# A change to a kernel

A Trainium2 kernel in raw Bass. Each change is traced through the code before it is run; then its result is given, and at the end why.

## The inputs

From the reference program:

~~~python
D_MODEL = 1024
BATCH = 1
SEQ = 256
DEPTH = 2
N_MIXERS = 2
N_RET_LAYERS = (DEPTH + 1) // 2
N_CONV_LAYERS = DEPTH // 2
RET_HEADS = D_MODEL // 256
RET_QK_DIM = D_MODEL // RET_HEADS
RET_V_DIM = 2 * D_MODEL // RET_HEADS
RET_CHUNK = 128
ROPE_BASE = 10000.0
CONV_WIDTH = 31
FF_DIM = 7 * D_MODEL // 2
N_EXPERTS = 8
TOP_K = 2
EPS = 1e-6
kernel_name = "hybrid_retention_conformer_moe"
_drawn_inputs = setup_inputs
def setup_inputs(seed: int = 0) -> dict:
    key = jax.random.key(seed)
    ks = jax.random.split(key, 20)
    f32 = jnp.float32
    D, F, E = D_MODEL, FF_DIM, N_EXPERTS
    ret_in = 2 * RET_HEADS * RET_QK_DIM + 2 * RET_HEADS * RET_V_DIM
    ret_v = RET_HEADS * RET_V_DIM
    def nrm(k, shape, fan_in):
        return jax.random.normal(k, shape, f32) * (fan_in ** -0.5)
    def gain(k, shape):
        return 1.0 + 0.02 * jax.random.normal(k, shape, f32)
    def bias(k, shape):
        return 0.02 * jax.random.normal(k, shape, f32)
    return {
        "x": jax.random.normal(ks[0], (BATCH, SEQ, D), f32),
        "positions": jnp.broadcast_to(jnp.arange(SEQ, dtype=jnp.int32)[None, :], (BATCH, SEQ)),
        "norm_mix_g": gain(ks[1], (DEPTH, D)),
        "norm_ffn_g": gain(ks[2], (DEPTH, D)),
        "final_norm_g": gain(ks[3], (D,)),
        "ret_w_in": nrm(ks[4], (N_RET_LAYERS, D, ret_in), D),
        "ret_w_out": nrm(ks[5], (N_RET_LAYERS, ret_v, D), ret_v),
        "conv_w_pw1": nrm(ks[6], (N_CONV_LAYERS, D, 2 * D), D),
        "conv_b_pw1": bias(ks[7], (N_CONV_LAYERS, 2 * D)),
        "conv_w_dw": nrm(ks[8], (N_CONV_LAYERS, CONV_WIDTH, D), CONV_WIDTH),
        "conv_b_dw": bias(ks[9], (N_CONV_LAYERS, D)),
        "conv_ln_g": gain(ks[10], (N_CONV_LAYERS, D)),
        "conv_ln_b": bias(ks[11], (N_CONV_LAYERS, D)),
        "conv_w_pw2": nrm(ks[12], (N_CONV_LAYERS, D, D), D),
        "conv_b_pw2": bias(ks[13], (N_CONV_LAYERS, D)),
        "ffn_w_gu": nrm(ks[14], (N_RET_LAYERS, D, 2 * F), D),
        "ffn_w_down": nrm(ks[15], (N_RET_LAYERS, F, D), F),
        "moe_w_router": nrm(ks[16], (N_CONV_LAYERS, D, E), D),
        "moe_w_gu": nrm(ks[17], (N_CONV_LAYERS, E, D, 2 * F), D),
        "moe_w_down": nrm(ks[18], (N_CONV_LAYERS, E, F, D), F),
    }
def setup_inputs(seed=0):
    import zlib
    import numpy as np
    out = dict(_drawn_inputs(seed))
    spreads = {}
    factors = {'final_norm_g': 9.07,
     'conv_b_pw1': 3.942,
     'conv_ln_g': 2.844,
     'conv_ln_b': 6.661,
     'conv_b_pw2': 4.827}
    for name, (base, spread) in spreads.items():
        noise = np.random.default_rng([zlib.crc32(name.encode()), seed]).standard_normal(out[name].shape)
        drawn = base * np.exp(spread * noise) if base else spread * noise
        out[name] = __import__('jax').numpy.asarray(drawn.astype(out[name].dtype))
    for name, factor in factors.items():
        out[name] = (out[name] * factor).astype(out[name].dtype)
    return out
~~~

## The kernel

This version passes the check below. Parts that the changes do not touch are left out, as marked.

~~~python
import numpy as np
import concourse.bass as bass
from concourse import mybir
from contextlib import ExitStack
SEQ, D, P = 256, 1024, 128
TILES = SEQ // P
HEADS, DQK, DV = 4, 256, 512
FF, NE = 3584, 8
TAPS = 31
EPS = 1e-6
BANK = 512
DC = D // P
# ... lines 13 to 22 left out
FULL, HALF_FULL = 1, 2
FEW, WIDE = 3, 4
MOE_BLOCKS = STEPS * STEP_BLOCKS
HALF = P // 2
VECTOR_CHUNKS = 5
QUARTER = D // 4
SOLO, MAINS, SIDE = 3, 4, 7
# ... lines 30 to 32 left out
def trunk(nc, x, positions, norm_mix_g, norm_ffn_g, final_norm_g, ret_w_in, ret_w_out, conv_w_pw1,
          conv_b_pw1, conv_w_dw, conv_b_dw, conv_ln_g, conv_ln_b, conv_w_pw2, conv_b_pw2, ffn_w_gu,
          ffn_w_down, moe_w_router, moe_w_gu, moe_w_down, c_mats, c_freq, c_decay, c_route, out):
    f32, f32r, i32 = mybir.dt.float32, mybir.dt.float32r, mybir.dt.int32
    ALU, ACT, AX = mybir.AluOpType, mybir.ActivationFunctionType, mybir.AxisListType
    ctx = ExitStack()
    with ctx:
        ctx.enter_context(nc.allow_non_contiguous_dma(reason="small vectors"))
        cursor = [(nc.sbuf_base + 63) // 64 * 64]
        def at(name, shape, dt, where=None):
            size = int(np.prod(shape[1:])) * 4
            off = cursor[0] if where is None else where
            if where is None:
                cursor[0] += (size + 63) // 64 * 64
            assert off + size <= nc.sbuf_usable_end, (name, off + size)
            return nc.alloc_sbuf_tensor_at(name, shape, dt, offset=off)
# ... lines 49 to 60 left out
        ident, earlier, ones, iota, fold, share = (mats[:, i, :] for i in range(6))
# ... lines 62 to 67 left out
        rstd = at("rstd", [P, 2], f32)
# ... lines 69 to 86 left out
        S = at("S", [P, 2, 384], f32, r_at + 8192)
# ... lines 88 to 101 left out
        conv_at = stage_at + 16384
# ... lines 103 to 109 left out
        warm = at("warm", [P, 2], f32, conv_at + 16384 + 9152 + 12288)
        diag = at("diag", [P, 8, P], f32, stage_at + 8192)
        zh = at("zh", [P, TILES, D], f32r, conv_at)
        zl = at("zl", [P, TILES, D], f32r, conv_at + 8192)
        hT32 = at("hT32", [P, DC, SEQ], f32, conv_at + 16384)
        m_at = conv_at + 24576
        yh = at("yh", [P, 2, D], f32r, m_at)
        yl = at("yl", [P, 2, D], f32r, m_at + 8192)
        onehot = at("onehot", [P, TILES, 2 * P], f32r, m_at + 16384)
        onehotT = at("onehotT", [P, 2, SEQ], f32r, m_at + 18432)
        identr = at("identr", [P, P], f32r, m_at + 20480)
        wr = at("wr", [P, DC, NE], f32, m_at + 20992)
        route = at("route", [P, NE * NE + 2 * NE], f32, m_at + 26048)
        perm = at("perm", [P, NE, NE], f32, m_at + 20992)
        sorted4 = at("sorted4", [P, 4, NE], f32, m_at + 21504)
        lg = at("lg", [P, TILES, NE], f32, m_at + 21504)
        srt = at("srt", [P, TILES, 8], f32, m_at + 21568)
        lgT = at("lgT", [NE, SEQ], f32, m_at + 21632)
        w64 = at("w64", [P, 2, TILES, 64], f32, m_at + 21632)
        rk = at("rk", [P, 8, TILES, NE], f32, m_at + 22656)
        tot = at("tot", [P, 4], f32, m_at + 23168)
        comb = at("comb", [P, TILES, NE + 1], f32, m_at + 23232)
        plan = at("plan", [P, 3, NE + 1], i32, m_at + 23360)
# ... lines 133 to 138 stand in the diff
        side_onehot = at("side_onehot", [P, TILES, 2 * P], f32r, gains_at + 4096)
        side_onehotT = at("side_onehotT", [P, 2, SEQ], f32r, gains_at + 6144)
        X = [xx[:, :, 0, :], xx[:, :, 1, :], xb0, xb1]
        bank = [ctx.enter_context(nc.psum_tensor(f"bank{i}", [P, BANK], f32)) for i in range(8)]
        def sem(name):
            return ctx.enter_context(nc.semaphore(name))
# ... lines 145 to 148 left out
        L = {n: sem(f"ld_{n}") for n in ("x0", "x1", "pos", "gain0", "gain1", "gain2", "gain3", "gain4", "mats", "ident",
# ... lines 150 to 205 left out
        zl_done = sem("zl_done")
# ... lines 207 to 215 left out
        gather2_ps = sem("gather2_ps")
# ... lines 217 to 219 left out
        onehot_done = sem("onehot_done")
        gather_ps = sem("gather_ps")
        xeh_done = sem("xeh_done")
# ... lines 223 to 228 stand in the diff
        wr_done = sem("wr_done")
        lgT_ps = sem("lgT_ps")
        lgT_done = sem("lgT_done")
# ... lines 232 to 264 left out
        SCAT_SIDE = [bank[6], bank[7], bank[1], bank[3]]
# ... lines 266 to 274 left out
        def _(sp):
# ... lines 276 to 286 left out
            for n in range(12):
                for half in range(2):
                    load(2 * n + half, cols(ret_w_in[0], half, n * BANK))
                if n == 0:
                    sp.dma_start(posi[:, :], positions[0].rearrange("(t p) -> p t", p=P)).then_inc(L["pos"], 16)
                    sp.dma_start(freq[:, :], c_freq.partition_broadcast(P)).then_inc(L["freq"], 16)
                    for i, w in enumerate((conv_b_dw, conv_ln_g, conv_ln_b)):
                        sp.dma_start(small[i * DC:(i + 1) * DC, :], w[0].rearrange("(c p) -> c p", p=P)).then_inc(L["small"], 16)
                    sp.dma_start(small[3 * DC:5 * DC, :], conv_b_pw1[0].rearrange("(c p) -> c p", p=P)).then_inc(L["small"], 16)
                    sp.dma_start(small[5 * DC:6 * DC, :], norm_ffn_g[1].rearrange("(c p) -> c p", p=P)).then_inc(L["small"], 16)
# ... lines 297 to 375 left out
        def _(pool):
# ... lines 377 to 380 left out
            def root(k):
                for t in range(TILES):
                    pool.wait_ge(ms_done, 2 * k + t + 1)
                    nc.gpsimd.tensor_tensor(rstd[:, t:t + 1], ms[:, t:t + 1], mhalf[:, 0:1], ALU.pow).then_inc(rstd_done, 1)
# ... lines 385 to 390 left out
            root(2)
            nc.gpsimd.memset(uT[:, :, 0:PAD], 0.0).then_inc(pad_set, 1)
            nc.gpsimd.memset(zeros[:, :].bitcast(f32), 0.0).then_inc(moe_set, 1)
# ... lines 394 to 399 stand in the diff
            nc.gpsimd.memset(plan[:, 0:2, 0:1], 0).then_inc(moe_set, 1)
            pool.wait_ge(var_sb, 1)
            nc.gpsimd.tensor_tensor(lnv[:, 1, :], lnv[:, 0, :], mhalf[:, 0:2], ALU.pow).then_inc(lnr_done, 1)
            root(3)
            def build_onehot(dst, place):
                for h in range(2):
                    for n in range(2 * TILES):
                        at_ = n % 2 * P + h * HALF
# ... lines 408 to 418 stand in the diff
        def _(act):
            seq = [0]
            def own(ins):
                seq[0] += 1
                ins.then_inc(act_seq, 1)
                act.wait_ge(act_seq, seq[0])
            act.dma_start(mats[:, 0, :], c_mats[:, 0, :]).then_inc(L["ident"], 16)
# ... lines 426 to 439 left out
            def hi(base, six=0):
# ... lines 441 to 443 left out
                nc.scalar.activation(whi[base % SPLIT][:, :], raw[base % RAW][:, :], ACT.Copy).then_inc(hi_done, 1)
            def xh_evac(k, tiles=range(TILES)):
                for t in tiles:
                    for q in range(2):
                        act.wait_ge(zT_done, 4 * k + 2 * t + q + 1)
                        nc.scalar.activation(xh[:, 4 * q:4 * q + 4, t, :],
                                             bank[2 * t + q][:, :].rearrange("p (c n) -> p c n", c=4),
                                             ACT.Copy).then_inc(xh_done, 1)
# ... lines 452 to 466 left out
            for n in range(1, 12):
                hi(2 * n)
                hi(2 * n + 1)
                if n == 1:
                    act.wait_ge(small_ps, 1)
                    nc.scalar.activation(smallT[:, :], bank[4][:, 256:304], ACT.Copy).then_inc(small_sb, 1)
                    nc.scalar.activation(wdwT[:, :], bank[4][:, 0:248], ACT.Copy).then_inc(small_sb, 1)
# ... lines 474 to 481 left out
            for h in range(HEADS):
                act.wait_ge(qkT_done, 2 * h + 1)
                nc.scalar.activation(qT[:, 2 * h:2 * h + 2, :], bank[QKT[2 * h]][:, :].rearrange("p (c n) -> p c n", c=2),
                                     ACT.Copy).then_inc(qTc, 1)
            def gate(h):
                for t in range(TILES):
                    act.wait_ge(o_free, 2 * h + t + 1)
                    act.wait_ge(gr_rstd, h + 1)
                    nc.scalar.activation(o[:, h, t, :], o[:, h, t, :], ACT.Copy,
                                         scale=gr[:, 1, 2 * h + t:2 * h + t + 1]).then_inc(gated, 1)
            def oTh_evac(h):
                for t in range(TILES):
                    act.wait_ge(oT_ps, 2 * h + t + 1)
                    nc.scalar.activation(oTh[:, 4 * h:4 * h + 4, t * P:(t + 1) * P],
                                         bank[6 + t][:, :].rearrange("p (c n) -> p c n", c=4), ACT.Copy).then_inc(oTh_done, 1)
# ... lines 497 to 569 left out
            def gate_sigmoid(q):
                act.wait_ge(pe_done, B_PW1 + 2 * q + 2)
                for m in range(2):
                    c = 2 * q + m
                    nc.scalar.activation(sig[:, c % 4, :], bank[pw1_bank(q) + 2 + m][:, 0:SEQ], ACT.Sigmoid,
                                         bias=smallT[:, 4 * DC + c:4 * DC + c + 1]).then_inc(sig_done, 1)
# ... lines 576 to 583 left out
            def build(m):
# ... lines 585 to 587 left out
                nc.scalar.activation(diag[:, m % 8, :], ident, ACT.Copy,
                                     scale=wdwT[:, k * DC + c:k * DC + c + 1]).then_inc(diag_done, 1)
# ... lines 590 to 610 left out
            for t in range(TILES):
                act.wait_ge(lnr_done, 1)
                nc.scalar.activation(diag[:, t, :], ident, ACT.Copy, scale=lnv[:, 1, t:t + 1]).then_inc(lnd_done, 1)
            for c in range(DC):
                act.wait_ge(yn_done, c + 1)
                own(nc.scalar.activation(y[:, c, :], y[:, c, :], ACT.Silu, bias=smallT[:, 2 * DC + c:2 * DC + c + 1],
                                         scale=smallT[:, DC + c:DC + c + 1]))
                nc.scalar.activation(xh[:, c, :, :], y[:, c, :].rearrange("p (t n) -> p t n", t=TILES), ACT.Copy).then_inc(vh_done, 1)
            hi(B_PW2 + 3)
            hi(B_MOE)
            for t in range(TILES):
# ... lines 622 to 624 left out
                nc.scalar.activation(hT32[:, 0:4, t * P:(t + 1) * P],
                                     bank[2 * t][:, :].rearrange("p (c n) -> p c n", c=4), ACT.Copy).then_inc(hT32_done, 1)
            squares(3, (1,))
            for t in range(TILES):
                act.wait_ge(lgT_ps, t + 1)
                nc.scalar.activation(lgT[:, t * P:(t + 1) * P], bank[4 + t][0:NE, 0:P], ACT.Copy).then_inc(lgT_done, 1)
            for t in range(TILES):
                act.wait_ge(z_done, 12 + 2 * t + 2)
                act.wait_ge(rstd_done, 6 + t + 1)
                nc.scalar.activation(zh[:, t, :], z[:, t, :], ACT.Copy, scale=rstd[:, t:t + 1]).then_inc(zh_done, 1)
            nc.scalar.activation(identr[:, :], ident, ACT.Copy).then_inc(zh_done, 1)
            act.wait_ge(lg_max, 1)
            nc.scalar.activation(rk[:, 0, :, :], rk[:, 7, :, :], ACT.Exp).then_inc(ex_done, 1)
            def xh_gathered(e):
                for q in range(2):
                    act.wait_ge(gather_ps, 2 * e + q + 1)
                    nc.scalar.activation(xh[:, 4 * q:4 * q + 4, 0, :], bank[q][:, :].rearrange("p (c n) -> p c n", c=4),
                                         ACT.Copy).then_inc(xeh_done, 1)
            def xh_gathered2(n):
                act.wait_ge(gather2_ps, n + 1)
# ... lines 645 to 648 left out
            def ohT_evac(e, tiles):
                act.wait_ge(ohT_ps, e + 1)
                nc.scalar.activation(onehotT[:, 0:tiles, :],
                                     bank[6][:, 0:tiles * SEQ].rearrange("p (s n) -> p s n", s=tiles),
                                     ACT.Copy).then_inc(ohT_done, 1)
            def y_hi(used):
                act.wait_ge(pe_done, used)
                for n in range(2):
                    nc.scalar.activation(yh[:, 0, n * BANK:(n + 1) * BANK], DOWN[0][n][:, :], ACT.Copy).then_inc(yh_done, 1)
# ... lines 658 to 684 left out
            def gate_out(s, before):
# ... lines 686 to 688 left out
                nc.scalar.activation(gate_in, bank[0][:, :], ACT.Copy).then_inc(silu_done, 1)
            def up_out(before):
                act.wait_ge(pe_done, before)
                nc.scalar.activation(up_in, bank[2][:, :], ACT.Copy).then_inc(hid_done, 1)
# ... lines 693 to 696 left out
            def hidT_hi(s):
                act.wait_ge(hid_done, 2 * s)
                nc.scalar.activation(hT[:, :, 0, HALF:P], hidT, ACT.Copy).then_inc(hTh_done, 1)
# ... lines 700 to 723 left out
            def side_gate(s, before, block, six, count):
                act.wait_ge(pe_done, before)
                act.wait_ge(hid_done, 2 * s)
                nc.scalar.activation(sgate[:, 1, :], bank[1][:, :], ACT.Copy).then_inc(gate1_out, 1)
# ... lines 728 to 755 left out
            def side_y_hi():
                act.wait_ge(side_done, 1)
                act.wait_ge(tile1_free, 2 * MAINS)
                for n in range(2):
                    nc.scalar.activation(yh[:, 0, n * BANK:(n + 1) * BANK], SIDE_DOWN[0][n][:, :], ACT.Copy).then_inc(yh_done, 1)
                nc.scalar.activation(yh[:, 1, :], acc[:, :], ACT.Copy).then_inc(side_yh_done, 1)
            def main_round(i, kind):
# ... lines 763 to 766 left out
                with act.If(i > 0):
                    act.wait_ge(ohT_ps, i + SOLO + 1)
                    nc.scalar.activation(onehotT[:, 0, :], bank[3][:, 0:SEQ], ACT.Copy).then_inc(ohT_done, 1)
# ... lines 770 to 785 left out
                with act.Else():
                    if kind == FEW:
                        hidT_hi(s + 8)
                    else:
                        hTh_evac(s + 8, 1)
            def next_main(i, kind):
                six, s = ROUND * i, S_MAIN + ROUND * i
# ... lines 793 to 798 stand in the diff
                with act.If(need < 1):
                    expert_few(e)
                with act.Else():
                    with act.If(need > 1):
                        expert(e, 2)
                    with act.Else():
# ... lines 805 to 820 left out
            with act.Else():
# ... lines 822 to 825 left out
            nc.scalar.activation(onehotT[:, 0, :], bank[5][:, 0:SEQ], ACT.Copy).then_inc(ohT_done, 1)
            act.wait_ge(side_ohT_ps, 1)
            nc.scalar.activation(side_onehotT[:, :, :], bank[4][:, :].rearrange("p (s n) -> p s n", s=2),
                                 ACT.Copy).then_inc(side_ohT_done, 1)
            act.wait_ge(side_gather_ps, 1)
            for q in range(4):
                for t, xb in enumerate((xb0, xb1)):
                    nc.scalar.activation(xb[:, 2 * q:2 * q + 2, 0:P], SIDE_ROWS[q][:, :, t, :],
                                         ACT.Copy).then_inc(side_xh_done, 1)
# ... lines 835 to 860 left out
        def _(dve):
            seq = [0]
            def own(ins):
                seq[0] += 1
                ins.then_inc(dve_seq, 1)
                dve.wait_ge(dve_seq, seq[0])
            def lo(base, six=0):
                dve.wait_ge(hi_done, base + 1 + 6 * six)
                nc.vector.tensor_tensor(wlo[base % SPLIT][:, :], raw[base % RAW][:, :],
                                        whi[base % SPLIT][:, :].bitcast(f32), ALU.subtract).then_inc(lo_done, 1)
            def mean_square(k, t):
                dve.wait_ge(ss_done, 2 * k + t + 1)
                nc.vector.tensor_scalar(ms[:, t:t + 1], ss[:, t:t + 1], 1.0 / D, EPS, ALU.mult, ALU.add).then_inc(ms_done, 1)
            def normalise(k, t, halves=(0, 1)):
                dve.wait_ge(L[f"gain{k}"], 16)
                dve.wait_ge(rstd_done, 2 * k + t + 1)
                for h in halves:
                    cols = slice(h * BANK, (h + 1) * BANK)
                    nc.vector.scalar_tensor_tensor(z[:, t, cols], res[:, t, cols], rstd[:, t:t + 1],
                                                   gains[:, k % 2, cols], ALU.mult, ALU.mult).then_inc(z_done, 1)
# ... lines 881 to 886 left out
            def xl_evac(k, tiles=range(TILES)):
                for t in tiles:
                    for q in range(2):
                        dve.wait_ge(xh_done, 4 * k + 2 * t + q + 1)
                        nc.vector.tensor_tensor(xl[:, 4 * q:4 * q + 4, t, :],
                                                bank[2 * t + q][:, :].rearrange("p (c n) -> p c n", c=4),
                                                xh[:, 4 * q:4 * q + 4, t, :].bitcast(f32),
                                                ALU.subtract).then_inc(xl_done, 1)
            def normalise_first(t):
                dve.wait_ge(gain_ps, 1)
                dve.wait_ge(rstd_done, t + 1)
                for h in range(2):
                    cols = slice(h * BANK, (h + 1) * BANK)
                    nc.vector.scalar_tensor_tensor(z[:, t, cols], res[:, t, cols], rstd[:, t:t + 1],
                                                   bank[4 + h][:, :], ALU.mult, ALU.mult).then_inc(z_done, 1)
# ... lines 902 to 928 left out
            nc.vector.tensor_scalar(ang[:, 1, :, :], ang[:, 2, :, :], -1.0, float(np.pi / 2), ALU.mult,
                                    ALU.add).then_inc(ang_done, 1)
# ... lines 931 to 962 left out
            def decayed(h):
# ... lines 964 to 966 left out
                nc.vector.tensor_tensor(S[:, h % 2, :], bank[6 + h % 2][:, 0:384], decay[:, h, :], ALU.mult).then_inc(s_sb, 1)
            def head(h):
                for t in range(TILES):
# ... lines 970 to 974 left out
                    if t == TILES - 1:
                        nc.vector.tensor_scalar(gr[:, 0, 2 * h:2 * h + 2], mv[:, 2 * h:2 * h + 2, 1], EPS, None,
                                                ALU.add).then_inc(gr_var, 1)
                for t in range(TILES):
                    m = 2 * h + t
                    nc.vector.scalar_tensor_tensor(o[:, h, t, :], bank[OB[h] + t][:, :], mv[:, m, 0:1], sg[:, h, t, :],
                                                   ALU.subtract, ALU.mult).then_inc(o_free, 1)
            def oTl_evac(h):
                for t in range(TILES):
                    dve.wait_ge(oTh_done, 2 * h + t + 1)
                    nc.vector.tensor_tensor(oTl[:, 4 * h:4 * h + 4, t * P:(t + 1) * P],
                                            bank[6 + t][:, :].rearrange("p (c n) -> p c n", c=4),
                                            oTh[:, 4 * h:4 * h + 4, t * P:(t + 1) * P].bitcast(f32),
                                            ALU.subtract).then_inc(oTl_done, 1)
# ... lines 989 to 1103 left out
            def tap(c, k):
# ... lines 1105 to 1109 left out
                if k == 0:
                    ins = nc.vector.tensor_scalar(y[:, c, :], uT[:, c, 0:SEQ], w, smallT[:, c:c + 1], ALU.mult, ALU.add)
                else:
                    ins = nc.vector.scalar_tensor_tensor(y[:, c, :], uT[:, c, k:k + SEQ], w, y[:, c, :], ALU.mult, ALU.add)
# ... lines 1114 to 1228 left out
            for t in range(TILES):
                place = rk[:, 5, t, :]
# ... lines 1231 to 1235 left out
            def first_onehot(tile):
                for h in range(2):
                    for t in range(TILES):
                        at_ = tile * P + h * HALF
# ... lines 1240 to 1243 left out
            for t in range(TILES):
                dve.wait_ge(zh_done, t + 1)
                nc.vector.scalar_tensor_tensor(zl[:, t, :], z[:, t, :], rstd[:, t:t + 1], zh[:, t, :].bitcast(f32),
                                               ALU.mult, ALU.subtract).then_inc(zl_done, 1)
            first_onehot(1).then_inc(onehot_done, 1)
# ... lines 1249 to 1253 left out
            nc.vector.tensor_tensor(plan[:, 0, 1:2], planf[:, 0, 0:1], planf[:, 2, 0:1], ALU.add).then_inc(plan_done, 1)
# ... lines 1255 to 1271 left out
            def later_slots():
# ... lines 1273 to 1279 left out
                for t in range(TILES):
                    place = sorted4[:, t, 1:NE]
# ... lines 1282 to 1285 left out
                last.then_inc(slots_done, 1)
            ahead = w64[:, 0, 0, :].rearrange("p (a b) -> p a b", a=NE)
            def later_plan():
# ... lines 1289 to 1293 left out
                nc.vector.tensor_tensor(plan[:, 0, 2:NE + 1], planf[:, 0, 1:NE], planf[:, 2, 1:NE], ALU.add).then_inc(order_done, 1)
# ... lines 1295 to 1303 left out
            def xl_gathered(e):
                for q in range(2):
                    dve.wait_ge(xeh_done, 2 * e + q + 1)
                    nc.vector.tensor_tensor(xl[:, 4 * q:4 * q + 4, 0, :], bank[q][:, :].rearrange("p (c n) -> p c n", c=4),
                                                   xh[:, 4 * q:4 * q + 4, 0, :].bitcast(f32), ALU.subtract).then_inc(xel_done, 1)
# ... lines 1309 to 1315 left out
            def y_lo(e):
                for n in range(2):
                    dve.wait_ge(yh_done, 2 * e + n + 1)
                    cols = slice(n * BANK, (n + 1) * BANK)
                    nc.vector.tensor_tensor(yl[:, 0, cols], DOWN[0][n][:, :], yh[:, 0, cols].bitcast(f32),
                                            ALU.subtract).then_inc(yl_done, 1)
# ... lines 1322 to 1360 left out
            def hidT_product(s):
                dve.wait_ge(hT_ps, 2 * s + 2)
                dve.wait_ge(silu_done, 2 * s + 2)
                nc.vector.tensor_tensor(hidT, bank[2][:, 0:2 * P].rearrange("p (c n) -> p c n", c=4), gateT,
                                        ALU.mult).then_inc(hid_done, 1)
            def hidT_lo(s):
                dve.wait_ge(hTh_done, s)
                nc.vector.tensor_tensor(hT[:, :, 0, P:P + HALF], hidT, hT[:, :, 0, HALF:P].bitcast(f32),
                                        ALU.subtract).then_inc(hTl_done, 1)
# ... lines 1370 to 1425 left out
            def side_y_lo():
                for n in range(2):
                    dve.wait_ge(yh_done, 2 * SIDE + n + 1)
                    cols = slice(n * BANK, (n + 1) * BANK)
                    nc.vector.tensor_tensor(yl[:, 0, cols], SIDE_DOWN[0][n][:, :], yh[:, 0, cols].bitcast(f32),
                                            ALU.subtract).then_inc(yl_done, 1)
                dve.wait_ge(side_yh_done, 1)
                nc.vector.tensor_tensor(yl[:, 1, :], acc[:, :], yh[:, 1, :].bitcast(f32), ALU.subtract).then_inc(side_yl_done, 1)
            def main_round(i, kind):
# ... lines 1435 to 1438 left out
                def second_tile():
                    with dve.If(i < 1):
                        side_sum(2 * i + 1, True)
                    with dve.Else():
# ... lines 1443 to 1447 left out
                    step_of(B_MAIN + 28, s + 5 + j, kind, kind, six + j)
                with dve.If(i < MAINS - 1):
                    end_of(s + 8, kind, B_MAIN + 48, six)
# ... lines 1451 to 1461 stand in the diff
                with dve.If(need < 1):
                    expert_few(e)
                with dve.Else():
                    with dve.If(need > 1):
                        expert(e, 2)
                    with dve.Else():
# ... lines 1468 to 1481 left out
            with dve.Else():
# ... lines 1483 to 1524 left out
        def _(pe):
# ... lines 1526 to 1533 left out
            def columns_lo(base, dst, half, t, kind, closing=True):
                for c in range(4):
                    kc, wl = 4 * half + c, wlo[base % SPLIT][:, c * BANK:(c + 1) * BANK]
                    both = X[t][:, kc, HALF:HALF + P] if kind == HALF_FULL else X[t][:, kc, 0:P]
# ... lines 1538 to 1604 left out
            def rows_lo(base, first_chunk, stop, t, kind, down=DOWN):
                for c in range(2):
                    kc = first_chunk + c
                    for n in range(2):
                        wl, dst = wlo[base % SPLIT][:, c * D + n * BANK:c * D + (n + 1) * BANK], down[t][n][:, :]
                        both = hTmix[:, kc, t, :] if kind == HALF_FULL else hTh[:, kc, t, :]
# ... lines 1611 to 1642 left out
            pe.wait_ge(L["ident"], 16)
            turn(0)
            for n in range(3):
# ... lines 1646 to 1649 left out
                if n == 0:
# ... lines 1651 to 1655 left out
                    nc.tensor.transpose(bank[4][:, 256:304], small[:, :], ident[0:48, 0:48]).then_inc(small_ps, 1)
# ... lines 1657 to 1911 left out
            def gather(tile, banks=None, rows_of=onehot, halfway=None):
                for c in range(DC):
                    dst = (banks or bank[2 * tile:2 * tile + 2])[c // 4][:, c % 4 * P:(c % 4 + 1) * P]
                    for t in range(TILES):
                        where = rows_of[:, t, tile * P:(tile + 1) * P]
                        nc.tensor.matmul(dst, zh[:, t, c * P:(c + 1) * P], where, start=t == 0, stop=False)
                        last = nc.tensor.matmul(dst, zl[:, t, c * P:(c + 1) * P], where, start=False, stop=t == TILES - 1)
                    if c == 3 and halfway is not None:
                        last.then_inc(halfway, 1)
                return last
            def first_gather():
                pe.wait_ge(moe_set, 5)
                for n in range(2):
                    nc.tensor.matmul(bank[n][:, :], zeros[:, 0:P], zeros[:, :], start=True, stop=False)
                pe.wait_ge(onehot0_done, 1)
                for part, final in ((zh, False), (zl, True)):
                    if final:
                        pe.wait_ge(zl_done, 2)
                    for c in range(DC):
                        for t in range(TILES):
                            last = nc.tensor.matmul(bank[c // 4][:, c % 4 * P:(c % 4 + 1) * P], part[:, t, c * P:(c + 1) * P],
# ... lines 1933 to 1945 stand in the diff
                    for t in range(TILES):
                        last = nc.tensor.matmul(dst[:, s * SEQ + t * P:s * SEQ + (t + 1) * P],
                                                rows_of[:, t, s * P:(s + 1) * P], identr[:, :], start=True, stop=True)
                return last
            def scatter(e, tiles, banks=SCAT, back=onehotT, halves=(0, 1)):
                for n in halves:
                    cols = slice(n * BANK, (n + 1) * BANK)
                    pe.wait_ge(yl_done, 2 * e + n + 1)
                    for t in range(TILES):
                        for s in range(tiles):
                            dst, where = banks[2 * t + n][:, :], back[:, s, t * P:(t + 1) * P]
# ... lines 1957 to 1959 left out
            def scatter_before(e):
# ... lines 1961 to 1963 left out
                with pe.Else():
                    scatter(e, 1)
            def gates_first(tile, six, rows_ready=None):
                for half in range(2):
                    if rows_ready is not None:
# ... lines 1969 to 1973 left out
                return last
            def expert(e, need):
                six, done = STEPS * e, STEPS * e + STEPS
# ... lines 1977 to 1983 stand in the diff
                    pe.wait_ge(yl_done, 2 * e + 1)
                    scatter_before(e)
                with pe.If(need > 1):
# ... lines 1987 to 1991 left out
                gate_turn(done, ident, need)
# ... lines 1993 to 1995 left out
                with pe.Else():
                    onehot_turn(1).then_inc(ohT_ps, 1)
                for n in range(2):
                    nc.tensor.matmul(DOWN[0][n][:, :], zeros[:, 0:P], zeros[:, :], start=True, stop=False)
                with pe.If(need > 1):
                    pe.wait_ge(ohT_done, e + 1)
                    for n in range(2):
                        nc.tensor.matmul(DOWN[1][n][:, :], zeros[:, 0:P], zeros[:, :], start=True, stop=False)
                expert_turn(done, need)
                with pe.Fori(0, STEPS - 1) as i:
# ... lines 2006 to 2012 left out
                    pe.wait_ge(hTl_done, done + 1 + i)
                    expert_rows(B_MOE + 8, 0, False, need, six + i)
                    expert_rows(B_MOE + 9, 2, False, need, six + i)
# ... lines 2016 to 2023 stand in the diff
            pe.wait_ge(zh_done, 3)
            first_gather()
            pe.wait_ge(plan_done, 1)
# ... lines 2027 to 2031 left out
            def main_columns(base, dst, half, need, six):
# ... lines 2033 to 2035 left out
                with pe.Else():
# ... lines 2037 to 2066 left out
            def side_products(base, s, need, need_main, six, free, turned=SOLO + 1):
# ... lines 2068 to 2078 left out
                for half in range(2):
# ... lines 2080 to 2085 left out
                    if half == 0:
                        pe.wait_ge(gate1_out, free)
                        with pe.If(need > 2):
                            nc.tensor.matmul(bank[1][:, :], ident, sgate[:, 1, :], start=True, stop=True).then_inc(gate1_ps, 1)
                        with pe.Else():
                            nc.tensor.matmul(bank[1][:, :], fold, sgate[:, 1, :], start=True, stop=True).then_inc(gate1_ps, 1)
            def side_turn(s, need):
# ... lines 2093 to 2095 left out
                with pe.Else():
                    chunk_turn(1, HALF_FULL)
                chunk_turn(0, FULL).then_inc(hT_ps, 2)
            def side_rows(base, need, six, blocks=(0, 1)):
                for r in blocks:
# ... lines 2101 to 2105 left out
                    with pe.Else():
# ... lines 2107 to 2110 left out
            def clear(banks):
                for dst in banks:
                    nc.tensor.matmul(dst[:, :], zeros[:, 0:P], zeros[:, :], start=True, stop=False)
            need = need_of(pe, SOLO)
            pe.wait_ge(xel_done, 2 * SOLO + 2)
            main_gates(B_MAIN, need, 0)
            pe.wait_ge(yl_done, 2 * SOLO + 1)
            scatter_before(SOLO)
# ... lines 2119 to 2124 stand in the diff
            main_turn(S_MAIN, need)
            side_gather().then_inc(side_gather_ps, 1)
            pe.wait_ge(ohT_done, SOLO + 1)
            pe.wait_ge(side_ohT_done, 1)
            clear(DOWN[0])
            side_need = need_of(pe, SIDE)
            for i in range(MAINS):
                six, s = ROUND * i, S_MAIN + ROUND * i
                need = need_of(pe, i + SOLO)
                with pe.Fori(0, 2) as j:
# ... lines 2135 to 2140 stand in the diff
                main_rows(B_MAIN + 20, 0, False, need, six)
                main_rows(B_MAIN + 21, 2, False, need, six)
                side_turn(s + 3, side_need)
# ... lines 2144 to 2154 left out
                main_turn(s + 4, need)
                with pe.Fori(0, 3) as j:
                    main_step(B_MAIN + 28, s + 5 + j, need, six + j)
# ... lines 2158 to 2165 stand in the diff
                    side_turn(s + 8, side_need)
                    pe.wait_ge(xel_done, 2 * (i + SOLO) + 4)
                    next_need = need_of(pe, i + SOLO + 1)
# ... lines 2169 to 2180 left out
                else:
                    pe.wait_ge(side_yl_done, 1)
                    scatter(SIDE, 2, SCAT_SIDE, side_onehotT)
# ... lines 2184 to 2186 left out
            pe.wait_ge(res_done, 2 * SIDE + 8)
# ... lines 2188 to 2204 left out
        same = np.where(rel >= 0, np.exp(np.maximum(rel, 0) * lg[h]), 0.0)
# ... lines 2206 to 2228 left out
~~~

## The check

Each version is built for the chip and then run in the instruction-level simulator with its race detector on. The run must end, and the outputs must be finite and agree with the reference within bounds. A version can fail by a data race, a semaphore race, a deadlock, NaN or inf, wrong values, a read of memory that it has not written, or a refusal by the build. The simulator fills memory that was never written with NaN and refuses most reads of bytes that still belong to an earlier tile.

## Change 1, to the kernel above

~~~diff
--- before.py
+++ after.py
@@ -133,6 +133,22 @@
         planf = at("planf", [P, 6, NE], f32, m_at + 23488)
         slot = at("slot", [P, NE, 2 * TILES, 2], f32, m_at + 23680)
         zeros = at("zeros", [P, BANK], f32r, m_at + 24000)
+        z_rows = nc.dram_tensor("z_rows", (SEQ + 1, D), f32, kind="Internal").ap()
+        table = nc.dram_tensor("slot_table", (2 * NE * P, 1), f32, kind="Internal").ap()
+        by_slot = table.rearrange("(p n) o -> p (n o)", p=P)
+        xg = at("xg", [P, 4, D], f32, conv_at)
+        fill = at("fill", [P, 2 * NE], f32, m_at + 21248)
+        token = at("token", [P, 3], f32, m_at + 21312)
+        row_of = at("row_of", [P, NE, 2], i32, m_at + 21376)
+        mark = at("mark", [P, TILES, NE], f32, m_at + 21632)
+        twice = at("twice", [P, NE], f32, m_at + 21696)
+        both = at("both", [P, TILES], f32, m_at + 21760)
+        cell = at("cell", [P, 2, TILES], f32, m_at + 21824)
+        second = at("second", [P, 2, TILES], f32, m_at + 21888)
+        address = at("address", [P, 2, TILES], i32, m_at + 21952)
+        doubled = at("doubled", [P, NE, 2], f32, m_at + 22016)
+        low = at("low", [P, NE, 2], f32, m_at + 22080)
+        folded = at("folded", [P, NE, 2], f32, m_at + 22144)
         xb0 = at("xb0", [P, DC, 2 * P], f32r, conv_at + 16384)
         xb1 = at("xb1", [P, DC, 2 * P], f32r, z_at)
         acc = at("acc", [P, D], f32, m_at + 12288)
@@ -223,6 +239,17 @@
         xel_done = sem("xel_done")
         xel2_done = sem("xel2_done")
         slots_done = sem("slots_done")
+        fill_set = sem("fill_set")
+        table_set = sem("table_set")
+        address_done = sem("address_done")
+        table_done = sem("table_done")
+        table_read = sem("table_read")
+        pool_seq = sem("pool_seq")
+        zn_done = sem("zn_done")
+        z_stored = sem("z_stored")
+        rows_in = sem("rows_in")
+        rows2_in = sem("rows2_in")
+        side_rows_in = sem("side_rows_in")
         gate1_out = sem("gate1_out")
         gate1_ps = sem("gate1_ps")
         onehot0_done = sem("onehot0_done")
@@ -394,6 +421,7 @@
             nc.gpsimd.memset(onehotT[:, :, :].bitcast(f32), 0.0).then_inc(moe_set, 1)
             nc.gpsimd.memset(comb[:, :, 0:1], 0.0).then_inc(moe_set, 1)
             nc.gpsimd.memset(rk[:, 5, 0, :], 0.0).then_inc(moe_set, 1)
+            nc.gpsimd.memset(fill[:, :], float(SEQ)).then_inc(fill_set, 1)
             nc.gpsimd.memset(tot[:, 0:1], 0.0).then_inc(yh_done, 2)
             nc.gpsimd.memset(tot[:, 1:2], 0.0).then_inc(yl_done, 2)
             nc.gpsimd.memset(tot[:, 2:3], 0.0).then_inc(scat_ps, 2)
@@ -408,11 +436,43 @@
                         last = nc.gpsimd.tensor_scalar(dst[:, n // 2, at_:at_ + HALF], iota[:, h * HALF:(h + 1) * HALF],
                                                        slot[:, place, n, h:h + 1], None, ALU.is_equal)
                 return last
-            pool.wait_ge(slots_done, 1)
+            def own(ins, n):
+                ins.then_inc(pool_seq, 1)
+                pool.wait_ge(pool_seq, n)
+            pool.wait_ge(fill_set, 1)
+            nc.gpsimd.dma_start(by_slot, fill[:, :]).then_inc(table_set, 16)
+            nc.gpsimd.dma_start(z_rows[SEQ:SEQ + 1, :].rearrange("o (a n) -> (o a) n", a=2),
+                                zeros[0:2, :].bitcast(f32)).then_inc(table_set, 16)
+            pool.wait_ge(table_set, 32)
+            pool.wait_ge(address_done, 1)
+            for k in range(2):
+                for t in range(TILES):
+                    nc.gpsimd.indirect_dma_start(out=table, out_offset=bass.IndirectOffsetOnAxis(ap=address[:, k, t:t + 1], axis=0),
+                                                 in_=token[:, t:t + 1], in_offset=None).then_inc(table_done, 16)
+            pool.wait_ge(table_done, 64)
+            flat = [a[:, :, :].rearrange("p e t -> p (e t)") for a in (low, folded, doubled, row_of)]
+            nc.gpsimd.dma_start(flat[0], by_slot).then_inc(table_read, 16)
+            for h in range(2):
+                nc.gpsimd.dma_start(flat[1][h * HALF:(h + 1) * HALF, :], by_slot[0:HALF, :]).then_inc(table_read, 16)
+            pool.wait_ge(table_read, 48)
+            own(nc.gpsimd.tensor_tensor(flat[1], flat[1], flat[0], ALU.subtract), 1)
+            own(nc.gpsimd.tensor_tensor(flat[1], flat[1], flat[2], ALU.mult), 2)
+            own(nc.gpsimd.tensor_tensor(flat[0], flat[0], flat[1], ALU.add), 3)
+            own(nc.gpsimd.tensor_copy(flat[3], flat[0]), 4)
+            def fetch(buffer, place, tile):
+                return nc.gpsimd.indirect_dma_start(
+                    out=xg[:, buffer, :], out_offset=None, in_=z_rows,
+                    in_offset=bass.IndirectOffsetOnAxis(ap=row_of[:, place, tile:tile + 1], axis=0))
+            pool.wait_ge(z_stored, 32)
             for place in range(1, SIDE):
                 pool.wait_ge(ohT_ps, place)
+                fetch(0, place, 0).then_inc(rows_in, 16)
+                if place < SOLO:
+                    fetch(1, place, 1).then_inc(rows2_in, 16)
                 build_onehot(onehot, place).then_inc(onehot_done, 1)
                 if place == 1:
+                    for t in range(2):
+                        fetch(2 + t, SIDE, t).then_inc(side_rows_in, 16)
                     build_onehot(side_onehot, SIDE).then_inc(side_onehot_done, 1)
             root(4)
         @block.scalar
@@ -793,6 +853,12 @@
                 begin(B_MAIN + 52, s + 9, kind, six)
             hi(B_MOE + 1)
             xh_gathered(0)
+            act.wait_ge(zl_done, 2)
+            for t in range(TILES):
+                nc.scalar.activation(z[:, t, :], z[:, t, :], ACT.Copy, scale=rstd[:, t:t + 1]).then_inc(zn_done, 1)
+            act.wait_ge(zn_done, 2)
+            for t in range(TILES):
+                act.dma_start(z_rows[t * P:(t + 1) * P, :], z[:, t, :]).then_inc(z_stored, 16)
             act.wait_ge(plan_done, 1)
             with act.Fori(0, SOLO) as e:
                 need = need_of(act, e)
@@ -1451,11 +1517,31 @@
                 with dve.Else():
                     end_of(s + 8, kind, None, six)
                     accumulate(SIDE, SCAT_SIDE, NE)
+            def row_addresses():
+                ranks = sorted4[:, 0:TILES, :]
+                nc.vector.tensor_scalar(doubled[:, :, 0], sorted4[:, 2, :], HALF + 0.5, None, ALU.is_lt)
+                nc.vector.tensor_scalar(doubled[:, :, 1], sorted4[:, 2, :], P + HALF + 0.5, None, ALU.is_lt)
+                nc.vector.tensor_scalar(twice[:, :], iota[:, 0:NE], 2.0, 1.0, ALU.mult, ALU.add)
+                nc.vector.reduce_sum(token[:, 2:3], earlier, AX.X)
+                own(nc.vector.tensor_scalar(mark[:, :, :], ranks, 0.5, None, ALU.is_gt))
+                own(nc.vector.tensor_tensor(mark[:, :, :], mark[:, :, :],
+                                            twice[:, :].unsqueeze(1).to_broadcast([P, TILES, NE]), ALU.mult))
+                own(nc.vector.scalar_tensor_tensor(mark[:, :, :], ranks, 2.0 * NE, mark[:, :, :], ALU.mult, ALU.add))
+                nc.vector.reduce_max(cell[:, 0, :], mark[:, :, :], AX.X)
+                own(nc.vector.reduce_sum(both[:, :], mark[:, :, :], AX.X))
+                own(nc.vector.tensor_tensor(cell[:, 1, :], both[:, :], cell[:, 0, :], ALU.subtract))
+                own(nc.vector.tensor_scalar(second[:, :, :], cell[:, :, :], 2.0 * NE * (P + 1) + 0.5, 1.0 - 2.0 * NE * P,
+                                            ALU.is_gt, ALU.mult))
+                for t in range(TILES):
+                    nc.vector.tensor_scalar(token[:, t:t + 1], token[:, 2:3], -1.0, P * (t + 1) - 1.0, ALU.mult, ALU.add)
+                nc.vector.scalar_tensor_tensor(address[:, :, :], cell[:, :, :], -2.0 * NE - 1, second[:, :, :], ALU.add,
+                                               ALU.add).then_inc(address_done, 1)
             xl_gathered(0)
             lo(B_MOE + 1)
             later_slots()
             later_plan()
             shares()
+            row_addresses()
             dve.wait_ge(plan_done, 1)
             with dve.Fori(0, SOLO) as e:
                 need = need_of(dve, e)
@@ -1933,13 +2019,19 @@
                                                     onehot[:, t, 0:P], start=False, stop=final and c % 4 == 3 and t == TILES - 1)
                         if final and c % 4 == 3:
                             last.then_inc(gather_ps, 1)
+            def turn_rows(buffer, banks, halfway=None):
+                for c in range(DC):
+                    last = nc.tensor.transpose(banks[c // 4][:, c % 4 * P:(c % 4 + 1) * P], xg[:, buffer, c * P:(c + 1) * P],
+                                               ident)
+                    if c == 3 and halfway is not None:
+                        last.then_inc(halfway, 1)
+                return last
             def side_gather():
+                pe.wait_ge(side_rows_in, 32)
                 for c in range(DC):
-                    dst = SCAT_SIDE[c // 2][:, c % 2 * SEQ:(c % 2 + 1) * SEQ]
                     for t in range(TILES):
-                        nc.tensor.matmul(dst, zh[:, t, c * P:(c + 1) * P], side_onehot[:, t, :], start=t == 0, stop=False)
-                        last = nc.tensor.matmul(dst, zl[:, t, c * P:(c + 1) * P], side_onehot[:, t, :], start=False,
-                                                stop=t == TILES - 1)
+                        at_ = c % 2 * SEQ + t * P
+                        last = nc.tensor.transpose(SCAT_SIDE[c // 2][:, at_:at_ + P], xg[:, 2 + t, c * P:(c + 1) * P], ident)
                 return last
             def onehot_turn(tiles, dst=bank[6], rows_of=onehot):
                 for s in range(tiles):
@@ -1977,7 +2069,11 @@
                 pe.wait_ge(onehot_done, e + 1)
                 with pe.If(need > 1):
                     nothing(bank[0])
-                    gather(1).then_inc(gather2_ps, 1)
+                    with pe.If(e > 0):
+                        pe.wait_ge(rows2_in, 16 * e)
+                        turn_rows(1, bank[2:4]).then_inc(gather2_ps, 1)
+                    with pe.Else():
+                        gather(1).then_inc(gather2_ps, 1)
                 with pe.Else():
                     nothing(bank[0]).then_inc(pe_done, 2)
                 with pe.If(e > 0):
@@ -2016,8 +2112,8 @@
                     expert_turn(done + 1 + i, need)
                 pe.wait_ge(silu_done, 2 * (done + STEPS))
                 pe.wait_ge(order_done, 1)
-                pe.wait_ge(onehot_done, e + 2)
-                gather(0, halfway=gather_ps).then_inc(gather_ps, 1)
+                pe.wait_ge(rows_in, 16 * e + 16)
+                turn_rows(0, bank[0:2], gather_ps).then_inc(gather_ps, 1)
                 pe.wait_ge(hTl_done, done + STEPS)
                 expert_rows(B_MOE + 40, 0, False, need, six)
                 expert_rows(B_MOE + 41, 2, True, need, six)
@@ -2119,6 +2215,7 @@
             pe.wait_ge(hTl_done, S_MAIN)
             main_ups(B_MAIN, S_MAIN, need, 0)
             pe.wait_ge(res_done, 2 * SOLO + 8)
+            pe.wait_ge(onehot_done, SOLO + 1)
             onehot_turn(1, bank[5]).then_inc(ohT_ps, 1)
             pe.wait_ge(side_onehot_done, 1)
             onehot_turn(2, bank[4], side_onehot).then_inc(side_ohT_ps, 1)
@@ -2135,6 +2232,7 @@
                     main_step(B_MAIN + 4, s + 1 + j, need, six + j)
                 if i > 0:
                     pe.wait_ge(tile1_free, 2 * i + 1)
+                    pe.wait_ge(onehot_done, i + SOLO + 1)
                     onehot_turn(1, bank[3]).then_inc(ohT_ps, 1)
                 side_products(B_MAIN + 16, s + 3, side_need, need, six, 2 * i + 1, i + SOLO + 1)
                 pe.wait_ge(hTl_done, s + 3)
@@ -2158,8 +2256,8 @@
                 if i < MAINS - 1:
                     side_products(B_MAIN + 46, s + 8, side_need, need, six, 2 * i + 2)
                     pe.wait_ge(silu_done, 2 * (s + 9))
-                    pe.wait_ge(onehot_done, i + SOLO + 2)
-                    gather(0, halfway=gather_ps).then_inc(gather_ps, 1)
+                    pe.wait_ge(rows_in, 16 * (i + SOLO + 1))
+                    turn_rows(0, bank[0:2], gather_ps).then_inc(gather_ps, 1)
                     pe.wait_ge(hTl_done, s + 8)
                     main_rows(B_MAIN + 50, 0, False, need, six)
                     main_rows(B_MAIN + 51, 2, True, need, six)
~~~

### Trace

1. The diff, in order.
 - Allocations: DRAM `z_rows` (257 rows) and `table` (2048 words); SBUF `xg` on `conv_at`, plus small arrays at m_at+21248..22208.
 - Semaphores: eleven new ones, `fill_set` to `side_rows_in`.
 - Pool memset: `fill` is set to 256.
 - Pool body: the table is filled, scattered into and read back; `row_of` is computed; rows are fetched into `xg`.
 - ACT: `z` is normalised in place and stored to `z_rows`.
 - DVE: `row_addresses` is added after `shares()`.
 - PE helpers: `turn_rows` is added; `side_gather` uses transposes.
 - PE expert: the second tile for e>0, and the next first tile, come from `xg`.
 - PE main: two `onehot_done` waits move to `onehot_turn`; `rows_in` takes their former place.

2. Space. `xg` is 4*1024*4 = 16384 bytes at conv_at, exactly `zh` (8192) plus `zl` (8192); hT32/xb0 begin at +16384. `wr` takes 8*8*4 = 256 bytes, so it ends at 21248. `fill` takes 21248..21312, `token` ends at 21324, `row_of` ends at 21440, and `sorted4` begins at 21504. `mark` to `folded` lie in 21632..22208, within w64/lgT, which end at 22656. No total grows.

3. Is `zh` or `zl` still read when `xg` is written? The first fetch is behind `pool.wait_ge(ohT_ps, place)` with place 1. PE raises ohT_ps in expert 0 after `gather(1).then_inc(gather2_ps, 1)`. The Trainium skill states that matmuls start and complete in program order, so `first_gather` and `gather(1)` are finished. DVE's read of `zh` precedes zl_done, on which PE waited. Later gathers are replaced by `turn_rows`. Closed.

4. Are the addresses right? For a selected expert e at 1-based rank r, mark is 16r+2e+1. Adding -17 gives 16(r-1)+2e, matching `(p n)` with n = 2e+tile. Rank 128 gives at most 2063, below 2064.5, so no shift. Rank 129 gives at least 2065, so 1-2048 is added: 2048+2e-2047 = 2e+1, which is partition 0 of tile 1. The token is P(t+1)-1 minus the row sum of `earlier`; if that sum is 127-p, the result is 128t+p. The contents of `earlier` and `sorted4[:, 2, :]` are left out. The dependent DVE operations sit behind `own` waits, and address_done follows the token writes.

5. Table path. The two fill DMAs reach 32 before the scatters. The four scatters use distinct table rows, and 64 is waited before the read. The three read-backs reach 48. The Pool operations each wait on pool_seq 1 to 4 before reuse, and `row_of` is complete before a fetch. Empty slots name row 256, written from `zeros[0:2, :]` as two runs of 512. Is `zeros` set? Its memset precedes that of `fill` on Pool, each core works in order, and fill_set 1 is waited. Closed.

6. In-place `z`. ACT waits zl_done 2, writes both tiles, waits zn_done 2, and then issues the stores. Pool waits z_stored 32. `xb1` at z_at is written only after side_gather_ps, behind side_rows_in and therefore behind z_stored. Other tenants of z_at may stand in omitted lines. ACT `rstd` reads precede root(4), which comes after the loop.

7. rows_in by hand. Place 1 is fetched after ohT_ps 1 and raises rows_in to 16; expert 0 waits 16*0+16. Place 2 is fetched after ohT_ps 2, raised in expert 1 after buffer 0 was turned, and gives 32. Place 3 gives 48 for expert 2. Main i=0 waits 64 and i=2 waits 96, the last fetch being place 6. Each buffer 0 fetch is consumed before the next is issued, so the count cannot be filled by a different transfer. Closed.

8. onehot_done is 1 from first_onehot, then 2 to 7 for places 1 to 6. The waits SOLO+1 = 4 and i+SOLO+1 = 5, 6, 7 are all reachable. `slots_done` is no longer awaited by Pool, but address_done comes later on DVE. Pool needs ohT_ps 1, which expert 0 gives before it waits rows_in 16; address_done and z_stored come before the loops. No cycle appears.

9. Buffer 1. Is the fetch for place 1 finished before that for place 2? Pool issues `fetch(1, place, 1).then_inc(rows2_in, 16)` for both places, whatever the expert's need. The only wait on rows2_in is `pe.wait_ge(rows2_in, 16 * e)`, inside `pe.If(need > 1)` and `pe.If(e > 0)`.
 - If the expert at place 1 has need above 1, PE waits 16, turns buffer 1, then raises ohT_ps to 2, and the second fetch is ordered.
 - Otherwise PE takes `nothing(bank[0]).then_inc(pe_done, 2)` and raises ohT_ps to 2 without waiting on rows2_in. Pool then writes all of `xg[:, 1, :]` again while no wait covers the first write. Its z_stored and table waits are older, and rows_in 16 counts the other buffer only.

10. Does sharing the Pool queue close this? The Trainium skill's DMA page says that transfers through the same engine are not ordered in their writes, and that only the full completion increment orders them. So two DMAs write the same 4096 bytes per partition unordered.

11. Which branch do the data take? 256 tokens choose 2 of 8 experts, 512 assignments, with a mean of 64. A second tile means more than 128 rows. The second largest expert would need twice the mean, so a need of at most 1 at place 1 is the likelier case, though routing skew could raise it. The order of places by size rests on omitted lines.

12. Side buffers 2 and 3 are fetched once, and side_rows_in 32 is the sum of exactly two transfers. The transposes use f32 `xg` with f32 `ident` into f32 banks and do not accumulate; gather_ps still rises twice per tile. These places close.

13. The addresses, counts and buffer 0 hold on the printed lines. The unclosed place is the rewrite of `xg[:, 1, :]` at place 2 when place 1 needs one tile or less. The forecast is a data race there; it depends on routing and on whether the detector treats same-queue DMAs as unordered, so a pass stays possible.

Verdict before the run: it fails with a data race (chance of passing: 45 in 100).

### Result

The version failed with a data race.

~~~text
RaceCondition: Single-core race (core 0)
WRITE(xg_130) without proper synchronization with prior op WRITE(xg_130) that updates rows2_in to 16, but this WRITE only waited on rows2_in >= 0. Both are SDMA packets (numbered per (queue, engine) ring, over the whole run, in the order their producers registered them): prior is packets on SWDGE queue 0 (qPoolDynamic) engines 0,1,2,3,4,5,6,7,8,9,10,11,12,13,14,15 (#10 on engine 0); current is packets on SWDGE queue 0 (qPoolDynamic) engines 0,1,2,3,4,5,6,7,8,9,10,11,12,13,14,15 (#14 on engine 0): same ring (engine 0), but no packet from #10 up to (not including) #14 carries DMB or WB, and a bi [cut]
Prior Instruction I-1355 :  PL DMACopy out=[dt.float32@xg_130_set+1024:[[4096, 128], [1, 1024]]] in=[dt.float32@z_rows_set:[[1024, 257], [1, 1024]], dt.int32@row_of_133_set+3:[[16, 128], [1, 1]], R[Pool_last_index_1353]] queue=qPoolDynamic mode=Copy oob_is_err=True cce_op=AluOpType.bypass single_packet=False ant_dge_precooked=False  update:S[rows2_in]+=16
Current Instruction I-1384 :  PL DMACopy out=[dt.float32@xg_130_set+1024:[[4096, 128], [1, 1024]]] in=[dt.float32@z_rows_set:[[1024, 257], [1, 1024]], dt.int32@row_of_133_set+5:[[16, 128], [1, 1]], R[Pool_last_index_1382]] queue=qPoolDynamic mode=Copy oob_is_err=True cce_op=AluOpType.bypass single_packet=False ant_dge_precooked=False  update:S[rows2_in]+=16
~~~

## Trying a fix

Steps 9 and 10 found this fault. Prior I-1355 is the place 1 fetch into `xg[:, 1, :]` and raises `rows2_in` to 16; current I-1384 is the place 2 fetch and waited for 0. The message is cut. Pool must itself wait, since PE's wait is conditional.

~~~diff
--- before.py
+++ after.py
@@ -468,4 +468,6 @@
                 pool.wait_ge(ohT_ps, place)
                 fetch(0, place, 0).then_inc(rows_in, 16)
+                if 1 < place <= SOLO:
+                    pool.wait_ge(rows2_in, 16 * (place - 1))
                 if place < SOLO:
                     fetch(1, place, 1).then_inc(rows2_in, 16)
~~~

At place 2 Pool waits for 16, so the first write has landed whatever branch PE took; at place 3 it waits for 32, so the last fetch never stays open. Both counts come from transfers Pool has already issued, so no cycle arises. PE's waits for 16 and 32 keep their meaning, and no space changes. A fault in the main rounds, or a left-out tenant of the reused bytes, may still have been hidden. Chance of passing: 75 in 100.

The patched version passed the check.

The run confirms that Pool's wait for 16 before the second fetch closes the reported race; the patched version was not run on a chip. The patch cures the fault. The missing order between two fetches into buffer 1, which it supplies, was the fault itself. The sentence before the diff that Pool must itself wait is too strong: a wait by PE for the same count on both branches, before it raises `ohT_ps` to 2, would order the second fetch too; that was not tried. The wait for 32 at place 3 guards no third fetch, since `if place < SOLO:` stops at place 2. It covers only possible left-out users of those bytes, holds back the later Pool work, and was not tested alone.

## Why change 1 failed

The rule comes from the Trainium skill's DMA page: transfers through one engine and queue are not ordered in their writes, and a kernel author orders them by waiting for the full completion increment.

Before the change no DMA fetched the rows of a tile: the later tiles were gathered from `zh` and `zl` by matmuls, and the bytes of buffer 1 held `zh[:, 1, :]`. Earlier uses of these bytes may stand in left-out lines.

A chip is exposed to the same unordered writes; whether an output would suffer was not run. Place 2 reads buffer 1 only if it needs a second tile. If the places are in order of falling size, which rests on left-out lines, place 2 needs none when place 1 needs one tile or less, and the unordered bytes are then not read by the printed lines.

The trace in hindsight. Steps 9 and 10 decided it, and they hold. The message settles the doubt of step 13 about the detector: same-ring DMAs are reported as unordered in their writes here, where no packet from the first up to the second carries DMB or WB; the rest of that sentence is cut. Its bound of 0 makes the branch that step 11 reached from the mean of 64 rows likely, though need is not printed. The pass of the patched version bears out the closures of the other steps as far as the check reaches. Steps 4, 6 and 11 rested in part on left-out lines.

To carry over. When DMAs refill one buffer in a loop, check that a wait on the earlier transfer's full completion count lies on every branch before the next issue, the branch that skips the consumer included; sharing a queue does not order the writes.
